# A change to a kernel

A Trainium2 kernel in raw Bass. Each change is traced through the code before it is run; then its result is given, and at the end why.

## The inputs

From the reference program:

~~~python
D_MODEL = 1024
BATCH = 1
SEQ = 256
DEPTH = 2
DEC_BATCH = 8
DEC_SEQ = 1
PAST_LEN = 256
PAGE_SIZE = 128
D_MIX = D_MODEL
HEAD_DIM = 64
GROUP_W = D_MIX // 4
C_A = GROUP_W
CONV_A_W = 31
H_B = GROUP_W // HEAD_DIM
DV_B = HEAD_DIM
DK_B = HEAD_DIM // 2
GLA_RANK = 16
GLA_TAU = 16.0
GLA_CHUNK = 64
C_C = GROUP_W
CONV_C_W = 3
H_D = GROUP_W // HEAD_DIM
DH_D = HEAD_DIM
Q_BLOCK = 128
FORGET_BIAS_INIT = 3.0
D_FF = ((8 * D_MODEL // 3 + 127) // 128) * 128
EPS = 1e-6
NEG_INF = -1e30
OFF_A = 0
N_A = 2 * C_A
OFF_B = OFF_A + N_A
N_B = 2 * H_B * DK_B + 2 * H_B * DV_B + GLA_RANK
OFF_C = OFF_B + N_B
N_C = 3 * C_C
OFF_D = OFF_C + N_C
N_D = 3 * H_D * DH_D + H_D
N_IN = OFF_D + N_D
kernel_name = 'hymba_style_conformer_gla_shortconv_fox_decoder_step'
F32 = jnp.float32
~~~

The reference program's inputs, by name, type and shape:

~~~text
x_prompt: float32 [1, 256, 1024]
x_sample: float32 [8, 1, 1024]
state_conv_a: float32 [2, 8, 30, 256]
state_gla: float32 [2, 8, 4, 32, 64]
state_conv_c: float32 [2, 8, 2, 256]
cache_k: float32 [2, 20, 128, 4, 64]
cache_v: float32 [2, 20, 128, 4, 64]
cache_logf: float32 [2, 20, 128, 4]
page_table: int32 [8, 2]
ffn1_pre_g: float32 [2, 1024]
ffn1_post_g: float32 [2, 1024]
ffn1_w_gate: float32 [2, 1024, 2816]
ffn1_w_up: float32 [2, 1024, 2816]
ffn1_w_down: float32 [2, 2816, 1024]
mix_pre_g: float32 [2, 1024]
mix_post_g: float32 [2, 1024]
w_in: float32 [2, 1024, 2836]
w_out: float32 [2, 1024, 1024]
a_conv_w: float32 [2, 31, 256]
a_conv_b: float32 [2, 256]
a_ln_g: float32 [2, 256]
a_ln_b: float32 [2, 256]
b_gate_w2: float32 [2, 16, 128]
b_gate_b: float32 [2, 128]
b_out_norm_g: float32 [2, 256]
c_conv_w: float32 [2, 3, 256]
d_forget_b: float32 [2, 4]
ffn2_pre_g: float32 [2, 1024]
ffn2_post_g: float32 [2, 1024]
ffn2_w_gate: float32 [2, 1024, 2816]
ffn2_w_up: float32 [2, 1024, 2816]
ffn2_w_down: float32 [2, 2816, 1024]
~~~

## The kernel

This version passes the check below. Parts that the changes do not touch are left out, as marked.

~~~python
from contextlib import ExitStack
import concourse.bass as bass
from concourse import mybir
F32 = mybir.dt.float32
F32R = mybir.dt.float32r
I32 = mybir.dt.int32
ALU = mybir.AluOpType
ACT = mybir.ActivationFunctionType
AX = mybir.AxisListType
P = 128
L = 2
D = 1024
TP, TD = 256, 8
NT = TP + TD
KD = D // P
FF = 2816
KF = FF // P
NPOOL, PAGE, NPAGES = 20, 128, 2
EPS = 1e-6
LN_HALF = -0.6931471805599453
TAPS_A, TAPS_C = 31, 3
H = 4
# ... lines 23 to 29 stand in the diff
ORDER = list(PHASES)
UNITS = 168
GROUP = 3
LEAD = 3
DN_TILES = [8, 8, 6]
PAR = {}
_at = 0
for _n, _w in (("pre", 24), ("post", 24), ("acw", 62), ("acb", 2), ("alg", 2), ("alb", 2), ("ba", 1),
               ("bng", 2), ("ccw", 6), ("bf", 1), ("wa2", P)):
    PAR[_n] = _at
    _at += _w
NPAR = _at
CON = {}
_at = 0
for _n, _w in (("ident", 128), ("ones", TP), ("blk", 128), ("tri", 3 * P), ("lvm", 7 * CH), ("rst", TP),
               ("hv", H * DV), ("hvt", 2 * P), ("sel", H * P), ("heads", 2 * P), ("dec", TD), ("own", 2 * H)):
    CON[_n] = _at
    _at += _w
NCON = _at
LEVELS = [0, 32, 16, 8, 4, 2, 1]
YB, YC, YD, YA = 0, 2, 4, 6
PATTERN = {"gu0": 4, "dn0": 12, "in": 24, "out": 8, "gu1": 4, "dn1": 12}
# ... lines 52 to 59 stand in the diff
    with ExitStack() as ctx:
        def sb(name, shape, dt=F32, scope=ctx):
            return scope.enter_context(nc.sbuf_tensor(name, shape, dt))
        resid = sb("resid", [P, KD, NT])
        hg_hi = sb("hg_hi", [P, KD, NT], F32R)
        hg_lo = sb("hg_lo", [P, KD, NT], F32R)
        yg = sb("yg", [P, KD, NT])
        ymix = yg
        raw = sb("raw", [P, RING, COLS])
        w_hi = sb("w_hi", [P, RING, COLS], F32R)
        w_lo = sb("w_lo", [P, RING, COLS], F32R)
        par_all = sb("par_all", [P, L, NPAR])
        par = sb("par", [P, NPAR])
# ... lines 73 to 90 left out
        proj = sb("proj", [P, 24, NT])
# ... lines 92 to 104 left out
        a_prod = smT_flat[:, 0:2 * TD * TAPS_A].rearrange("p (c b t) -> p c b t", c=2, b=TD)
# ... lines 106 to 111 left out
        sg = sb("sg", [P, 2, NT])
        a_pad = sb("a_pad", [P, 2, TAPS_A - 1 + TP])
# ... lines 114 to 121 left out
        a_dec = sb("a_dec", [P, 2, TD, TAPS_A])
# ... lines 123 to 135 left out
        a_sqr = sg
        lf, cf = y_sq[0:H, 0, :], y_sq[0:H, 1, :]
        ub = [ctx.enter_context(nc.psum_tensor(f"ub{i}", [P, 512], F32)) for i in range(2)]
# ... lines 139 to 145 left out
        taps_sum = ub[3]
        S = {n: ctx.enter_context(nc.semaphore(n)) for n in per}
        landed = [ctx.enter_context(nc.semaphore(f"landed{i}")) for i in range(RING)]
# ... lines 149 to 152 left out
        def sig(name, times=1, n=1):
            tally[name] = tally.get(name, 0) + n * times
            return S[name], n
        def at(l, name, k):
            assert not isinstance(k, int) or k + INIT.get(name, 0) > 0, (name, k)
            return S[name], l * per[name] + k + INIT.get(name, 0)
# ... lines 159 to 163 left out
        def steps(eng, phase, l, body, pattern=4, peel_first=False):
            first, n = PHASES[phase]
            turns = n // pattern
            def turn(i, reps):
                for s in range(pattern):
                    idx, ph, row = i * pattern + s + LEAD, phase, l
                    if reps == 1 and idx >= n:
                        ph, idx = ORDER[(ORDER.index(phase) + 1) % len(ORDER)], idx - n
                        row = l + 1 if phase == "dn1" else l
                    width = DN_TILES[(s + LEAD) % 3] * P if ph.startswith("dn") else COLS
                    if ph.startswith("dn") and ph != phase:
                        width = DN_TILES[idx % 3] * P
                    if ph == "in":
                        width = KD * IN_WIDTH[idx]
# ... lines 178 to 180 left out
                    body(i, s, reps, dict(
                        index=idx, phase=ph, layer=row,
                        weights=ins["w_" + ph], row=row * PHASES[ph][1] + idx, width=width,
                        slot=(s + LEAD) % RING, number=l * UNITS + first + i * pattern + s + LEAD,
                        turn=l * (UNITS // RING) + first // RING + i * (pattern // RING) + (s + LEAD) // RING))
            if peel_first:
                turn(0, 1)
            if turns > 1 + peel_first:
                with eng.Fori(int(peel_first), turns - 1) as i:
# ... lines 190 to 211 stand in the diff
            eng.dma_start(raw[:, lead["slot"], 0:lead["width"]],
                          lead["weights"][bass.ds(row, 1), :, 0:lead["width"]].rearrange("a p c -> p (a c)"))\
               .then_inc(landed[lead["slot"]], 16)
        def round_unit(eng, lead, reps):
            if lead is None:
                return
            w, slot = lead["width"], lead["slot"]
            eng.wait_ge(landed[slot], (lead["turn"] + 1) * 16)
            eng.wait_ge(S["unit_done"], lead["number"] + 1)
            eng.activation(w_hi[:, slot, 0:w], raw[:, slot, 0:w], ACT.Copy).then_inc(*sig("hi_ready", reps))
        def rest_unit(eng, lead, reps):
            if lead is None:
                return
            if pooled(lead["phase"], lead["index"]):
                return
            w, slot = lead["width"], lead["slot"]
# ... lines 228 to 235 stand in the diff
                   .then_inc(*sig("rest_half"))
        def fourth_unit(l, phase):
            first = PHASES[phase][0]
            return dict(index=3, phase=phase, layer=l, width=COLS, slot=3, number=l * UNITS + first + 3, turn=l * (UNITS // RING) + first // RING)
        def final(l, q):
            return q == 2 and l == L - 1
        def first_unit(s):
            return dict(index=s, phase="gu0", layer=0, weights=ins["w_gu0"], row=s, width=COLS, slot=s, number=s, turn=0)
        def multiply_unit(eng, out, slot, x_hi, x_lo, tiles, k0, first, last, reps, ready=None):
            for k in range(tiles):
                if ready:
                    ready(k0 + k)
                a_hi, a_lo = (w[:, slot, k * P:(k + 1) * P] for w in (w_hi, w_lo))
                eng.matmul(out, a_hi, x_hi[:, k0 + k, :], start=(first and k == 0), stop=False)
                eng.matmul(out, a_hi, x_lo[:, k0 + k, :], start=False, stop=False)
                mm = eng.matmul(out, a_lo, x_hi[:, k0 + k, :], start=False, stop=(last and k == tiles - 1))
            mm.then_inc(*sig("unit_done", reps))
        def unit_bank(n):
            return ub[n if n < 4 else n % 2]
        def multiply_first(eng, l, phase, x_hi, x_lo, banks, widths, ready, count):
            for k in range(KD):
# ... lines 257 to 263 stand in the diff
                    out = banks[s][0:m, 0:NT]
                    eng.matmul(out, a_hi, x_hi[:, k, :], start=k == 0, stop=False)
                    eng.matmul(out, a_hi, x_lo[:, k, :], start=False, stop=False)
                    mm = eng.matmul(out, a_lo, x_hi[:, k, :], start=False, stop=k == KD - 1)
                    if k == KD - 1:
                        mm.then_inc(*sig("unit_done"))
        block = ctx.enter_context(nc.Block())
        @block.sync
        def _(sp):
            sp.dma_start(gain0[:, :], ins["gain0"]).then_inc(x_in[0], 16)
            for k in range(KD):
                if k < LEAD:
# ... lines 276 to 278 left out
            sp.dma_start(par_all[:, :, :], ins["par"]).then_inc(setup, 16)
# ... lines 280 to 312 left out
            def store_states(l, part):
                if part == 0:
                    sp.wait_ge(*at(l, "proj", 18))
                    store(l, "kv", proj[:, DKK:DKK + 4, :].rearrange("p a b -> p (a b)"))
                    sp.wait_ge(*at(l, "b_sd", 1))
                    store(l, "sb", st[:, :, :].rearrange("p a b -> p (a b)"))
                if part == 1:
                    sp.wait_ge(*at(l, "a_in", 2))
                    store(l, "sa", a_dec[:, :, :, :].rearrange("p c b t -> p (c b t)"))
                    sp.dma_start(outs["pa"][bass.ds(l, 1)].rearrange("a p c t -> p (a c) t"), a_pad[:, :, TP:TP + TAPS_A - 1])\
                      .then_inc(*sig("stored", n=16))
                if part == 2:
                    sp.wait_ge(*at(l, "b_S", 3))
# ... lines 326 to 346 left out
            for l in range(L):
                for phase in ORDER:
                    def turn(i, s, reps, lead):
                        load_unit(sp, lead, reps)
                        if phase == "dn0":
                            load_past(l, s)
                        if phase == "in":
                            mix(l, s)
                        if phase == "gu1" and isinstance(i, int) and i == 0:
                            store_states(l, s)
                    steps(sp, phase, l, turn, 24 if phase == "dn0" else PATTERN[phase], peel_first=phase == "gu1")
            sp.wait_ge(S["stored"], L * per["stored"] + INIT["stored"])
# ... lines 359 to 363 left out
        def _(pe):
            def feed_forward(l, q):
                f = q // 2
                gu, dn = f"gu{f}", f"dn{f}"
                def gate_up(i, s, reps):
                    t = i * 4 + s
                    pe.wait_ge(S["split_done"], l * UNITS + PHASES[gu][0] + t + 1 + RING)
# ... lines 371 to 382 left out
                def down(i, s, reps):
                    n, part = i * 4 + s // 3, s % 3
                    pe.wait_ge(S["split_done"], l * UNITS + PHASES[dn][0] + i * 12 + s + 1 + RING)
                    if part == 0:
                        pe.wait_ge(*at(l, "y_scaled", q * 8 + n - 1))
                    multiply_unit(pe, ub[s // 3 % 2][:, 0:NT], s % RING, act_hi, act_lo, DN_TILES[part], 8 * part,
# ... lines 389 to 404 left out
            def after(l, **counts):
                pe.wait_ge(setup, 16 * 3)
                for name, k in counts.items():
                    pe.wait_ge(*at(l, name, k))
            def rows(i):
                return slice(CH * i, CH * (i + 1))
            def gla_level(l, i):
                if i == 0:
                    after(l, b_qs=1, proj=4)
                    k_in, q_in = proj[:, BK, :], proj[:, BQ, :]
                else:
                    after(l, b_kt=i)
                    k_in, q_in = qk[:, i % 2, 1, :], qk[:, i % 2, 0, :]
                if i >= 1:
                    after(l, b_msk=i)
                for c in range(4):
                    for h in range(H):
                        r, col = slice(DK * h, DK * (h + 1)), h * 512 + c // 2 * CH
                        mm = pe.matmul(quad[rows(c % 2), col:col + CH], k_in[r, c * CH:(c + 1) * CH], q_in[r, c * CH:(c + 1) * CH],
                                       start=True, stop=True)
                mm.then_inc(*sig("b_sc"))
            def transposes(bank, src, name):
                for g in range(2):
                    for j in range(2):
# ... lines 429 to 435 stand in the diff
                    mm = pe.transpose(mb[3][:, g * P:(g + 1) * P], qk[:, 1, 1, g * P:(g + 1) * P], ident)
                mm.then_inc(*sig("b_kdT"))
            def gla_updates(l):
                after(l, b_vx=2, b_msk=7)
                for j in range(2):
                    mm = pe.matmul(mb[0][:, :], const("hvt", P * 2)[:, j * P:(j + 1) * P], v_diag[:, j * TD:(j + 1) * TD, :], start=j == 0, stop=j == 1)
                mm.then_inc(*sig("b_vb"))
                after(l, b_vt=1, b_kdt=1, b_msk=7)
                for c in range(4):
# ... lines 445 to 447 left out
            def gla_outputs(l):
                after(l, b_S=3, b_kvd=1, b_msk=7, b_qe=1)
# ... lines 450 to 459 left out
                after(l, b_prod=1)
# ... lines 461 to 469 left out
            def conv_sum(l):
                after(l, a_tap=2 * TAPS_A, a_db=1, d_sm=4)
                for c in range(2):
                    mm = pe.matmul(ub[2][:, 0:NT], ones, ymix[:, YA + c, :], start=c == 0, stop=c == 1)
# ... lines 474 to 479 left out
            def fox_scores(l, h):
                after(l, d_qm=2, d_cf=2, proj=16, b_rs=2, b_og=3)
                for out, q0, n in ((fox_bank[h][:, 0:P], 0, P), (fox_bank[h][:, P:3 * P], P, TP)):
                    pe.matmul(out, qm[:, h, q0:q0 + P], proj[:, DKK + h // 2, 0:n], start=True, stop=False)
# ... lines 484 to 536 left out
            def mix(l, n):
                if n == 3:
                    after(l, proj=1)
                    pe.matmul(mb[2][:, 0:NT], par[0:16, PAR["wa2"]:PAR["wa2"] + P], proj[0:16, ALR, :], start=True, stop=True).then_inc(*sig("b_z"))
# ... lines 541 to 559 left out
                if n == 20:
                    decode_back(l)
                    after(l, proj=18, d_sm=4)
                    transposes(mb[2], proj[:, DVV:DVV + 2, :], "d_vT")
# ... lines 564 to 568 left out
                    decode_outputs(l, 1)
                    for h in range(H):
                        fox_transposes(l, h)
                if n == 23:
                    conv_var(l)
                    decode_gather(l)
                    fox_outputs(l)
            def mixer(l):
                multiply_first(pe, l, "in", hg_hi, hg_lo, ub, IN_WIDTH, "hg_ready", 0)
                pe.wait_ge(*at(l, "h_acc", 9))
# ... lines 579 to 585 stand in the diff
                        pe.wait_ge(*at(l, "proj", {4: 1, 5: 2}.get(n, n - 1)))
                    multiply_unit(pe, unit_bank(n)[:, 0:NT], n % RING, hg_hi, hg_lo, KD, 0, True, True, 1)
                    mix(l, n)
                pe.wait_ge(*at(l, "proj", 24))
                pe.wait_ge(*at(l, "d_pt", 4))
                multiply_first(pe, l, "out", ym_hi, ym_lo, ub, [P] * GROUP, "ym_ready", 0)
                for n in range(GROUP, KD):
                    pe.wait_ge(S["split_done"], l * UNITS + PHASES["out"][0] + n + 1 + RING)
                    if n >= 4:
                        pe.wait_ge(*at(l, "y_scaled", 8 + n - 3))
                    multiply_unit(pe, ub[n % 4][:, 0:NT], n % RING, ym_hi, ym_lo, KD, 0, True, True, 1)
# ... lines 597 to 602 left out
        def _(act):
# ... lines 604 to 608 left out
            def output_tile(l, q, n, bank, b, reps):
                act.wait_ge(*at(l, "y_acc", 8 * q + n))
                act.activation(y_sq[:, b, :], bank[:, 0:NT], ACT.Square).then_inc(*sig("y_sq", reps))
                act.activation(yg[:, n, :] if isinstance(n, int) else yg[:, bass.ds(n, 1), :].rearrange("p a c -> p (a c)"),
                               bank[:, 0:NT], ACT.Copy,
                               scale=par[:, PAR["post"] + q * 8 + n:PAR["post"] + q * 8 + n + 1] if isinstance(n, int)
                               else par[:, bass.ds(PAR["post"] + q * 8 + n, 1)]).then_inc(*sig("y_scaled", reps))
# ... lines 616 to 622 left out
            def boundary(l, q):
# ... lines 624 to 629 left out
                for k in range(KD):
                    act.wait_ge(*at(l, "h_ready", 8 * q + k + 1))
                    input_tile(l, q, k, par[:, PAR["pre"] + 8 * q:PAR["pre"] + 8 * q + 8])
            def feed_forward(l, q):
                f = q // 2
                gu, dn = f"gu{f}", f"dn{f}"
                def gate_up(i, s, reps, lead):
# ... lines 637 to 640 left out
                    if isinstance(i, int) and i == 0 and s == 1:
                        input_norm(l, q)
                        act.preload_act_table(ACT.Silu)
                    if s % 2:
                        j, b = i * 2 + s // 2, s // 2
                        act.wait_ge(*at(l, "gu_read", f * 44 + 2 * j + 1))
                        act.activation(silu_s[:, b, :], gate_s[:, b, :], ACT.Silu).then_inc(*sig("silu_ready", reps))
# ... lines 648 to 654 left out
                act.preload_act_table_set("natural_log_exp_and_others")
                def down(i, s, reps, lead):
                    round_unit(act, lead, reps)
                    if s % 3 == 2:
                        n, b = i * 4 + s // 3, s // 3 % 2
                        act.wait_ge(S["unit_done"], l * UNITS + PHASES[dn][0] + i * 12 + s + 1 + RING)
# ... lines 661 to 663 left out
            def after(l, **counts):
                for name, k in counts.items():
                    act.wait_ge(*at(l, name, k))
# ... lines 667 to 674 left out
            def level_decays(l, i):
                after(l, b_D=2 * i if i < 7 else 13)
                if i >= 3:
                    after(l, b_kt=i - 2)
                act.activation(lv[:, 2 + i % 2, :], lv[:, i % 2, :], ACT.Exp, scale=1 / GLA_TAU).then_inc(*sig("b_E"))
            def mix(l, n):
                if n == 4:
                    after(l, b_z=1)
                    softplus(l, soft[:, :], mb[2][:, 0:NT], par[:, PAR["ba"]:PAR["ba"] + 1], "b_sp")
                if n == 2:
                    after(l, proj=2)
                    softplus(l, lft[:, :], proj[0:H, FG, :], par[0:H, PAR["bf"]:PAR["bf"] + 1], "d_sp")
                if n == 4:
# ... lines 688 to 703 stand in the diff
                    act.activation(vtok[:, :, :].rearrange("p a b -> p (a b)"), mb[2][:, :], ACT.Copy).then_inc(*sig("b_vt"))
                    after(l, b_kdT=1)
                    act.activation(kdt[:, :, :].rearrange("p a b -> p (a b)"), mb[3][:, 0:TP], ACT.Copy).then_inc(*sig("b_kdt"))
                if n == 14:
                    after(l, proj=14, d_qz=1)
                    for i in range(2):
                        act.activation(qm[rows(i), i::2, :], proj[rows(i), DQ:DQ + 2, :], ACT.Copy).then_inc(*sig("d_qm"))
                    for j in range(2):
                        for i in range(2):
                            spots = qd[:, 258 * j + i:258 * j + i + 264].rearrange("p (u x) -> p u x", u=2)[:, :, 0:128:32]
                            act.activation(spots[rows(i)], proj[rows(i), DQ + j, TP:NT].rearrange("p (u v) -> p u v", u=2), ACT.Copy)\
                               .then_inc(*sig("d_qd"))
                if n == 16:
                    after(l, b_o=1)
                    o = ymix[:, YB:YB + 2, 0:TP].rearrange("p j (g c t) -> p j g c t", g=2, c=2)
# ... lines 719 to 722 left out
                    act.activation(ymix[:, YB:YB + 2, TP:NT], mb[2][:, 0:16].rearrange("p (b j) -> p j b", j=2), ACT.Copy).then_inc(*sig("b_og"))
                if n == 18:
                    after(l, b_gn=1)
                    for j in range(2):
                        act.activation(o_rs[:, j, :], mb[j][:, 0:NT], ACT.Ln, bias=biases[:, 0:1], scale=1.0 / DV).then_inc(*sig("b_rs"))
                    for j in range(2):
                        after(l, b_rs=j + 1)
                        act.activation(o_rs[:, j, :], o_rs[:, j, :], ACT.Exp, scale=-0.5).then_inc(*sig("b_rs"))
                if n == 17:
                    after(l, b_og=3)
                    act.activation(o_sq[:, :, :], ymix[:, YB:YB + 2, :], ACT.Square).then_inc(*sig("b_osq"))
# ... lines 734 to 746 left out
                if n == 22:
                    round_mixed(l, YB)
                    after(l, a_cen=2)
                    act.activation(a_sqr[:, :, :], ymix[:, YA:YA + 2, :], ACT.Square).then_inc(*sig("a_sq"))
                    for h in range(H):
                        probabilities(l, h)
                if n == 23:
# ... lines 754 to 757 left out
                    act.preload_act_table(ACT.Silu)
                    after(l, d_o=1)
                    act.activation(ymix[:, YD:YD + 2, 0:TP], mb[2][:, :].rearrange("p (a b) -> p a b", a=2), ACT.Copy).then_inc(*sig("d_y"))
                if n == 24:
                    round_mixed(l, YC)
                    after(l, a_nrm=1)
                    for c in range(2):
                        act.activation(ymix[:, YA + c, :], ymix[:, YA + c, :], ACT.Silu, scale=par[:, PAR["alg"] + c:PAR["alg"] + c + 1],
                                       bias=par[:, PAR["alb"] + c:PAR["alb"] + c + 1]).then_inc(*sig("a_y"))
                    round_mixed(l, YD)
                    round_mixed(l, YA)
            def round_mixed(l, first):
                after(l, **{YB: dict(b_y=1), YA: dict(a_y=2), YD: dict(d_y=1, d_dy=1), YC: dict(c_y=1, c_y1=1)}[first])
                for k in (first, first + 1):
                    act.activation(ym_hi[:, k, :], ymix[:, k, :], ACT.Copy).then_inc(*sig("ym_hi"))
# ... lines 773 to 775 left out
            def mixer(l):
# ... lines 777 to 783 left out
                def outp(i, n, reps, lead):
                    round_unit(act, lead, reps)
                    if n == 0:
                        act.preload_act_table_set("natural_log_exp_and_others")
                    act.wait_ge(S["unit_done"], l * UNITS + PHASES["out"][0] + n + 1 + RING)
# ... lines 789 to 792 left out
            act.preload_act_table_set("natural_log_exp_and_others")
            act.wait_ge(started, 4)
            for k in range(KD):
                act.wait_ge(x_in[k], 16 * (1 + (k == 0)))
                if k < LEAD:
                    round_unit(act, first_unit(k), 0)
                act.activation(hg_hi[:, k, :], resid[:, k, :], ACT.Copy, scale=gain0[:, k:k + 1]).then_inc(S["hg_hi"], 1)
                if k >= 2:
                    act.wait_ge(S["h_acc"], k)
                act.activation(h_sq[:, k % 2, :], resid[:, k, :], ACT.Square).then_inc(S["h_sq"], 1)
# ... lines 803 to 808 left out
        def _(dve):
# ... lines 810 to 820 left out
            def boundary(l, q):
# ... lines 822 to 824 left out
                for k in range(KD + 2):
# ... lines 826 to 834 left out
                    if k >= 2:
                        input_rest(l, q, k - 2, par[:, PAR["pre"] + 8 * q:PAR["pre"] + 8 * q + 8])
            def feed_forward(l, q):
                f = q // 2
                gu, dn = f"gu{f}", f"dn{f}"
                def gate_up(i, s, reps, lead):
# ... lines 841 to 844 left out
                    if s % 2:
                        dve.wait_ge(S["unit_done"], l * UNITS + PHASES[gu][0] + i * 4 + s + RING)
# ... lines 847 to 849 left out
                        dve.wait_ge(S["unit_done"], l * UNITS + PHASES[gu][0] + i * 4 + s + 1 + RING)
# ... lines 851 to 856 left out
            def after(l, **counts):
                for name, k in counts.items():
                    dve.wait_ge(*at(l, name, k))
# ... lines 860 to 876 left out
            def level_keys(l, i):
# ... lines 878 to 881 left out
                dve.tensor_tensor(qk[:, i % 2, first:, :], proj[:, BQ + first:BK + 1, 0:TP],
                                  lv[:, 2 + i % 2, :].unsqueeze(1).to_broadcast([P, 2 - first, TP]), ALU.mult).then_inc(*sig("b_kt"))
            def level_mask(l, i):
                after(l, b_sc=i + 1)
                found = quad[:, :].rearrange("p (h x) -> p h x", h=H)[:, :, 0:P].rearrange("p h (g t) -> p g h t", g=2)
                out = scores[:, :].rearrange("p (g h t) -> p g h t", g=2, h=H)
                mask = const("lvm", 7 * CH)[:, i * CH:(i + 1) * CH].unsqueeze(1).unsqueeze(1).to_broadcast([P, 2, H, CH])
                if i == 0:
                    dve.tensor_tensor(out, found, mask, ALU.mult).then_inc(*sig("b_msk"))
                else:
                    dve.copy_predicated(out, mask.bitcast(I32), found).then_inc(*sig("b_msk"))
            def conv_taps(l, first, last):
# ... lines 894 to 906 stand in the diff
                    after(l, d_sp=3, proj=2)
                    log_sigmoid(l, lf[:, :], proj[0:H, FG, :], par[0:H, PAR["bf"]:PAR["bf"] + 1], lft[:, :], "d_lf")
                    after(l, d_lf=2)
# ... lines 910 to 916 stand in the diff
                    dve.tensor_tensor_scan(bc[:, 0:TP], const("rst", TP), la[:, 0:TP], 0.0, ALU.mult, ALU.add).then_inc(*sig("b_bc"))
                    dve.tensor_copy(bc[:, TP:NT], la[:, TP:NT]).then_inc(*sig("b_bc"))
                    after(l, b_bc=2)
                    level_exponents(l, 1)
                if 6 <= n <= 12:
                    level_mask(l, n - 6)
                if 5 <= n <= 11:
# ... lines 924 to 931 stand in the diff
                       .then_inc(*sig("a_in"))
                if n == 12:
                    after(l, proj=12)
                    for j in range(2):
                        dve.tensor_tensor(v_diag[:, j * TD:(j + 1) * TD, :], proj[:, BV + j, TP:NT].unsqueeze(2).to_broadcast([P, TD, DV]),
                                          const("lvm", CH).unsqueeze(1).to_broadcast([P, TD, CH]), ALU.mult).then_inc(*sig("b_vx"))
                if n == 13:
                    after(l, past=PAST, b_eb=1)
                    dve.tensor_tensor(st[:, :, :], st[:, :, :], eb[:, TP:NT].unsqueeze(2).to_broadcast([P, TD, DV]), ALU.mult).then_inc(*sig("b_sde"))
                    dve.tensor_tensor(qe[:, :], proj[:, BQ, 0:TP], eb[:, 0:TP], ALU.mult).then_inc(*sig("b_qe"))
                if n == 14:
                    after(l, b_kv=1, b_vb=1)
                    for c in range(2):
                        dve.tensor_tensor(state[:, c::2, :], (ub[2], mb[1])[c][:, :].rearrange("p (g v) -> p g v", g=2),
                                          const("hv", H * DV).unsqueeze(1).to_broadcast([P, 2, H * DV]), ALU.mult).then_inc(*sig("b_kvm"))
                    dve.tensor_tensor(st_tmp[:, :, :], mb[0][:, :].rearrange("p (b v) -> p b v", v=DV),
                                      proj[:, BK, TP:NT].unsqueeze(2).to_broadcast([P, TD, DV]), ALU.mult).then_inc(*sig("b_kvd"))
                    after(l, b_kvm=2)
                    for c in range(1, 4):
                        if c > 1:
                            after(l, b_S=c - 1)
                        dve.scalar_tensor_tensor(state[:, c, :], state[:, c - 1, :], eb[:, (c + 1) * CH - 1:(c + 1) * CH], state[:, c, :],
                                                 ALU.mult, ALU.add).then_inc(*sig("b_S"))
                    after(l, b_kvd=1, b_sde=1)
                    dve.tensor_tensor(st[:, :, :], st[:, :, :], st_tmp[:, :, :], ALU.add).then_inc(*sig("b_sd"))
                    after(l, b_sd=1)
                    dve.tensor_tensor(st_tmp[:, :, :], st[:, :, :], proj[:, BQ, TP:NT].unsqueeze(2).to_broadcast([P, TD, DV]), ALU.mult)\
                       .then_inc(*sig("b_prod"))
                if n == 16:
# ... lines 961 to 963 left out
                    for i in range(2):
                        r = slice(CH * i, CH * (i + 1))
                        dve.tensor_tensor(spots[r, 0, i, :, :, :], proj[r, DQ:DQ + 2, TP:NT].rearrange("p j (u v) -> p j u v", u=2),
                                          proj[r, DKK:DKK + 2, TP:NT].rearrange("p j (u v) -> p j u v", u=2), ALU.mult).then_inc(*sig("d_pm"))
                if n == 17:
                    after(l, past=PAST, lfn_in=128)
                    dve.tensor_tensor_scan(tail[:, :], const("ones", TP), lfp[:, :], 0.0, ALU.mult, ALU.add).then_inc(*sig("d_ct"))
                    after(l, d_ct=1)
                    dve.tensor_tensor(dstat[:, 0:1], tail[:, TP - 1:TP], lfn[:, :], ALU.add).then_inc(*sig("d_ct"))
                    after(l, d_ct=2)
                    dve.tensor_scalar(tail[:, :], tail[:, :], -1.0, dstat[:, 0:1], ALU.mult, ALU.add).then_inc(*sig("d_ct"))
                if n == 18:
                    after(l, d_dsc=2, d_new=1, d_ct=3)
# ... lines 977 to 980 left out
                    after(l, a_in=2)
                    for c in range(2):
                        dve.tensor_tensor(a_prod[:, c, :, :], a_dec[:, c, :, :],
                                          par[:, PAR["acw"] + c * TAPS_A:PAR["acw"] + (c + 1) * TAPS_A].unsqueeze(1).to_broadcast([P, TD, TAPS_A]),
                                          ALU.mult).then_inc(*sig("a_dp"))
                    after(l, a_dp=2)
                    dve.tensor_reduce(ymix[:, YA:YA + 2, TP:NT], a_prod[:, :, :, :], AX.X, ALU.add).then_inc(*sig("a_dr"))
                    after(l, a_dr=1)
                    dve.tensor_tensor(ymix[:, YA:YA + 2, TP:NT], ymix[:, YA:YA + 2, TP:NT],
                                      par[:, PAR["acb"]:PAR["acb"] + 2].unsqueeze(2).to_broadcast([P, 2, TD]), ALU.add).then_inc(*sig("a_db"))
                if n == 19:
                    after(l, d_dex=1)
                    dve.reciprocal(dstat[:, 3:4], dstat[:, 2:3]).then_inc(*sig("d_dri"))
                    after(l, d_dri=1)
# ... lines 995 to 1002 stand in the diff
                if n == 20:
# ... lines 1004 to 1010 stand in the diff
                    after(l, b_t=2)
                    dve.tensor_tensor(ymix[:, YB:YB + 2, :], ymix[:, YB:YB + 2, :], o_rs[:, :, :], ALU.mult).then_inc(*sig("b_y"))
                if n == 21:
                    short_conv(l, 0)
                if n == 22:
                    after(l, a_sum=1)
                    for c in range(2):
                        dve.scalar_tensor_tensor(ymix[:, YA + c, :], ub[2][:, 0:NT], -1.0 / 256, ymix[:, YA + c, :], ALU.mult, ALU.add)\
                           .then_inc(*sig("a_cen"))
                    after(l, d_dpn=1, proj=18)
                    dve.tensor_tensor(d_tmp[:, :].rearrange("p (j b) -> p j b", j=2), mb[2][:, 0:2 * TD].rearrange("p (j b) -> p j b", j=2),
                                      proj[:, DVV:DVV + 2, TP:NT], ALU.mult).then_inc(*sig("d_dt"))
# ... lines 1023 to 1029 left out
                if n == 24:
                    short_gate(l, 1)
                    after(l, a_rsd=2)
                    dve.tensor_tensor(ymix[:, YA:YA + 2, :], ymix[:, YA:YA + 2, :], a_rs[:, :].unsqueeze(1).to_broadcast([P, 2, NT]), ALU.mult)\
                       .then_inc(*sig("a_nrm"))
                    after(l, d_dg=1)
                    dve.tensor_tensor(ymix[:, YD:YD + 2, TP:NT], mb[3][:, 0:2 * TD].rearrange("p (j b) -> p j b", j=2),
                                      d_tmp[:, :].rearrange("p (j b) -> p j b", j=2), ALU.add).then_inc(*sig("d_dy"))
            def behind(l, n):
                if n in TAPS:
                    conv_taps(l, *TAPS[n])
# ... lines 1041 to 1047 left out
            def short_conv(l, c):
                z, y, name = z_pad[:, c, :], ymix[:, YC + c, :], ("c_z", "c_z1")[c]
                w = [par[:, PAR["ccw"] + c * TAPS_C + t:PAR["ccw"] + c * TAPS_C + t + 1] for t in range(TAPS_C)]
                after(l, b_y=1, proj=20 + 2 * c)
                dve.memset(z[:, 0:2], 0.0).then_inc(*sig(name))
                dve.tensor_tensor(z[:, 2:], proj[:, CC + 2 * c, 0:TP], proj[:, CX + 2 * c, 0:TP], ALU.mult).then_inc(*sig(name))
                dve.tensor_tensor(z_dec[:, c, :, 2], proj[:, CC + 2 * c, TP:NT], proj[:, CX + 2 * c, TP:NT], ALU.mult).then_inc(*sig(name))
# ... lines 1055 to 1063 left out
            def short_gate(l, c):
                y = ymix[:, YC + c, :]
                after(l, proj=23 + c)
                dve.tensor_tensor(y, y, proj[:, CB + c, :], ALU.mult).then_inc(*sig(("c_y", "c_y1")[c]))
            def rest_mixed(l, first):
                for k in (first, first + 1):
                    dve.wait_ge(*at(l, "ym_hi", k + 1))
                    dve.tensor_tensor(ym_lo[:, k, :], ymix[:, k, :], ym_hi[:, k, :].bitcast(F32), ALU.subtract)\
# ... lines 1072 to 1075 left out
            def mixer(l):
                def evacuate(n):
                    m = IN_WIDTH[n]
                    dve.wait_ge(S["unit_done"], l * UNITS + PHASES["in"][0] + n + 1 + RING)
                    dve.tensor_tensor(proj[0:m, n, :], unit_bank(n)[0:m, 0:NT], rs_h[0:m, :], ALU.mult).then_inc(*sig("proj"))
                def inp(i, s, reps, lead):
# ... lines 1082 to 1085 left out
                    if s == 12:
                        after(l, b_sc=7, b_msk=6)
# ... lines 1088 to 1096 left out
                for first in (YC, YD, YA):
# ... lines 1098 to 1103 left out
            for k in range(KD):
                if k < LEAD:
                    rest_unit(dve, first_unit(k), 0)
                dve.wait_ge(S["hg_hi"], k + 1)
                dve.wait_ge(x_in[k], 16 * (1 + (k == 0)))
                dve.scalar_tensor_tensor(hg_lo[:, k, :], resid[:, k, :], gain0[:, k:k + 1], hg_hi[:, k, :].bitcast(F32),
                                         ALU.mult, ALU.subtract).then_inc(S["hg_ready"], 1)
            dve.wait_ge(setup, 16 * 3)
            for l in range(L):
                dve.wait_ge(*at(l, "hg_ready", 0))
                dve.tensor_copy(par[:, :], par_all[:, bass.ds(l, 1), :].rearrange("p a c -> p (a c)")).then_inc(*sig("par_ready"))
# ... lines 1115 to 1118 left out
        def _(pool):
# ... lines 1120 to 1155 left out
            def after(l, **counts):
                for name, k in counts.items():
                    pool.wait_ge(*at(l, name, k))
            def clear_pads(l):
                pool.wait_ge(setup, 16 * 3)
                pool.wait_ge(S["unit_done"], l * UNITS + PHASES["in"][0] + RING)
                after(l, stored=0)
                pool.memset(a_pad[:, :, 0:TAPS_A - 1], 0.0).then_inc(*sig("a_z"))
                pool.memset(qm[:, :, :], 0.0).then_inc(*sig("d_qz"))
            for t, name in ((qd[:, :], started), (pm[:, :], zeroed), (lfp[:, :], S["stored"]), (lfn[:, :], S["stored"])):
                pool.memset(t, 0.0).then_inc(name, 1)
            for n, name in enumerate(("split_done", "unit_done", "gu_read", "y_scaled", "silu_ready", "act_ready", "act_lo", "y_acc", "y_sum", "stored")):
                pool.memset(z_t[:, 0, n:n + 1], 0.0).then_inc(S[name], 1 if name == "stored" else INIT[name])
            pool.memset(h_acc[:, :], 0.0).then_inc(S["h_acc"], 1)
            for k in range(KD):
                pool.wait_ge(S["h_sq"], k + 1)
                pool.wait_ge(S["h_acc"], k + 1)
                pool.tensor_tensor(h_acc[:, :], h_acc[:, :], h_sq[:, k % 2, :], ALU.add).then_inc(S["h_acc"], 1)
# ... lines 1174 to 1181 stand in the diff
OUTS = {"h": (P, KD, NT), "kv": (L, P, 4 * NT), "pf": (L, H, TP), "sf": (L, H * TD, 1), "sb": (L, P, TD * DV), "pc": (L, P, 2, 2),
        "pa": (L, P, 2, TAPS_A - 1), "sa": (L, P, 2 * TD * TAPS_A), "sc": (L, P, 2 * TD * TAPS_C)}
for _h in range(H):
    OUTS[f"pb{_h}"] = (L, DK, DV)
def states_in(a, g):
    import numpy as np
    f = np.ascontiguousarray
    for n, taps in (("a", TAPS_A), ("c", TAPS_C)):
        rows = np.zeros((L, P, 2, TD, taps), np.float32)
# ... lines 1191 to 1197 left out
def results(r):
# ... lines 1199 to 1201 left out
    rows = {n: r["s" + n].reshape(L, P, 2, TD, taps)[..., 1:] for n, taps in (("a", TAPS_A), ("c", TAPS_C))}
# ... lines 1203 to 1214 left out
    assert tally == full, {k: (full.get(k), tally.get(k)) for k in set(full) | set(tally) if full.get(k) != tally.get(k)}
LAST = {"hg_hi": 8, "h_sq": 8, "h_acc": 9, "hg_ready": 8, "z_ready": 4, "h_ready": 4, "hi_ready": LEAD, "split_done": LEAD}
PERS = {
    "past": 304, "keys_in": 256, "stored": 192, "lfn_in": 128, "values_in0": 128, "values_in1": 128, "unit_done":
    168, "h_sum": 3, "y_sum": 3, "b_z": 1, "b_sc": 7, "b_vT": 1, "b_kdT": 1, "b_vb": 1, "b_kv": 1, "d_dsc": 2,
    "b_o": 1, "b_od": 1, "d_new": 1, "d_qd": 4, "d_dpn": 1, "d_dg": 1, "d_dall": 1, "d_sc": 4, "d_vT": 1, "b_gn": 1, "d_dpT": 1, "d_dpv": 2,
    "a_sum": 1, "d_pT": 4, "a_var": 1, "d_o": 1, "hi_ready": 168, "rh_ready": 6, "silu_ready": 44, "act_hi": 44,
    "y_sq": 24, "y_scaled": 24, "ry_ready": 6, "hg_hi": 24, "h_sq": 24, "b_qs": 1, "b_sp": 3, "b_eb": 1, "b_E":
    7, "d_sp": 3, "a_sg": 1, "b_sg": 1, "b_vt": 1, "b_kdt": 1, "d_qm": 2, "b_og": 3, "b_osq": 1,
# ... lines 1224 to 1233 stand in the diff
    import numpy as np
    return np.ascontiguousarray(a.reshape(L, k, P, n, P).transpose(0, 3, 2, 1, 4)).reshape(L * n, P, k * P)
def kernel(**inputs):
    import numpy as np
    import concourse.bacc as _bacc
    from concourse.bass_utils import run_bass_kernel_spmd as _run
    g = {k: np.asarray(v) for k, v in inputs.items()}
    f32 = np.float32
    a = {}
    for f in (0, 1):
        gate, up = (packed(g[f"ffn{f + 1}_w_{n}"], KD, KF) for n in ("gate", "up"))
        gu = np.stack([gate, up], 1).reshape(L * 44, P, COLS)
        a[f"w_gu{f}"] = np.concatenate([gu, np.zeros((LEAD, P, COLS), f32)])
# ... lines 1247 to 1249 left out
    order = {YA: 0, YB: 2, YC: 4, YD: 6}
# ... lines 1251 to 1254 left out
    at = {ALR: off_b + 768, FG: off_d + 768, BQ: off_b, BK: off_b + 128, AV: 0, AV + 1: 128, AG: 256, AG + 1: 384,
          BG: off_b + 512, BG + 1: off_b + 640, BV: off_b + 256, BV + 1: off_b + 384}
    for i in range(6):
        at[DQ + i] = off_d + i * P
    for c in range(2):
        at[CB + c], at[CC + 2 * c], at[CX + 2 * c] = (off_c + (2 * i + c) * P for i in range(3))
# ... lines 1261 to 1267 left out
    par = np.zeros((P, L, NPAR), f32)
    def put(name, x, off=0):
        par[0:x.shape[0], :, PAR[name] + off:PAR[name] + off + x.shape[2]] = x
# ... lines 1271 to 1276 left out
    put("acw", g["a_conv_w"].reshape(L, TAPS_A, 2, P).transpose(3, 0, 2, 1).reshape(P, L, 62))
# ... lines 1278 to 1285 left out
    a["par"] = par
# ... lines 1287 to 1318 left out
~~~

## The check

Each version is built for the chip and then run in the instruction-level simulator with its race detector on. The run must end, and the outputs must be finite and agree with the reference within bounds. A version can fail by a data race, a semaphore race, a deadlock, NaN or inf, wrong values, a read of memory that it has not written, or a refusal by the build. The simulator fills memory that was never written with NaN and refuses most reads of bytes that still belong to an earlier tile.

## Change 1, to the kernel above

~~~diff
--- before.py
+++ after.py
@@ -23,7 +23,7 @@
 DK, DV, CH = 32, 64, 64
 GLA_TAU = 16.0
 COLS = KD * P
-ALR, FG, BQ, BK, AG, BG, AV, BV, DQ, DKK, DVV, CC, CX, CB = 0, 1, 2, 3, 4, 6, 8, 10, 12, 14, 16, 18, 19, 22
+ALR, FG, BQ, BK, AG, AV, BG, BV, DQ, DKK, DVV, CC, CX, CB = 0, 1, 2, 3, 4, 6, 8, 10, 12, 14, 16, 18, 19, 22
 IN_WIDTH = [16, 4] + [P] * 22
 RING = 4
 PHASES = {"gu0": (0, 44), "dn0": (44, 24), "in": (68, 24), "out": (92, 8), "gu1": (100, 44), "dn1": (144, 24)}
@@ -52,8 +52,9 @@
 PAST = 16 * (3 + TD * NPAGES)
 STORES = 12
 WARM = 8
-POOLED = tuple(range(14, 24))
-TAPS = {12: (0, 2), 13: (2, 7), 15: (7, 12), 16: (12, 16), 17: (16, 20), 18: (20, 23), 19: (23, 27), 20: (27, 31)}
+POOLED = [("in", n) for n in range(14, 24)] + [("out", n) for n in range(3)]
+TAPS = {9: (0, 1), 10: (1, 2), 11: (2, 3), 12: (3, 5), 13: (5, 9), 15: (9, 14), 16: (14, 18), 17: (18, 22), 18: (22, 25), 19: (25, 28), 20: (28, 31)}
+TAPS_PSUM = TAPS[12][0]
 INIT = {"split_done": RING, "unit_done": RING, "gu_read": 4, "y_scaled": 2, "silu_ready": 2, "act_ready": 2, "act_lo": 2,
         "hg_hi": 8, "h_sq": 8, "h_acc": 9, "hg_ready": 8, "y_acc": 1, "y_sum": 1, "stored": 3}
 def decoder_kernel(nc, ins, outs, per, tally):
@@ -190,22 +191,20 @@
                     turn(i, turns - 1 - peel_first)
             turn(turns - 1, 1)
         def pooled(phase, idx):
-            return phase == "in" and idx in POOLED
-        def pool_count(idx):
-            return 2 * POOLED.index(idx) + 2
+            return (phase, idx) in POOLED
+        def pool_count(phase, idx):
+            return 2 * POOLED.index((phase, idx)) + 2
         def turn_before(lead):
             if lead["phase"] == "out" and lead["index"] < RING:
                 return "in", lead["index"] + PHASES["in"][1] - RING
             return lead["phase"], lead["index"] - RING
         def pooled_just_before(lead):
-            if lead["phase"] == "out":
-                return len(POOLED) if lead["index"] == 0 else 0
-            return 0
+            return len(POOLED) if lead["phase"] == "out" and lead["index"] == LEAD else 0
         def load_unit(eng, lead, reps):
             if lead is None:
                 return
             if lead["phase"] in ("in", "out") and pooled(*turn_before(lead)):
-                eng.wait_ge(*at(lead["layer"], "rest_half", pool_count(turn_before(lead)[1])))
+                eng.wait_ge(*at(lead["layer"], "rest_half", pool_count(*turn_before(lead))))
             else:
                 eng.wait_ge(S["split_done"], lead["number"] + 1)
             row = lead["row"] if isinstance(lead["row"], int) else eng.snap(lead["row"])
@@ -228,8 +227,8 @@
             eng.wait_ge(S["hi_ready"], lead["number"] + 1)
             eng.tensor_tensor(w_lo[:, slot, 0:w], raw[:, slot, 0:w], w_hi[:, slot, 0:w].bitcast(F32), ALU.subtract)\
                .then_inc(*sig("split_done", reps, 1 + pooled_just_before(lead)))
-        def rest_halves(eng, l, n):
-            eng.wait_ge(S["hi_ready"], l * UNITS + PHASES["in"][0] + n + 1)
+        def rest_halves(eng, l, phase, n):
+            eng.wait_ge(S["hi_ready"], l * UNITS + PHASES[phase][0] + n + 1)
             for half in range(2):
                 part = slice(half * COLS // 2, (half + 1) * COLS // 2)
                 eng.tensor_tensor(w_lo[:, n % RING, part], raw[:, n % RING, part], w_hi[:, n % RING, part].bitcast(F32), ALU.subtract)\
@@ -257,7 +256,10 @@
                 for s in range(GROUP):
                     m = widths[s]
                     if k == 0:
-                        eng.wait_ge(S["split_done"], l * UNITS + PHASES[phase][0] + s + 1 + RING)
+                        if pooled(phase, s):
+                            eng.wait_ge(*at(l, "rest_half", pool_count(phase, s)))
+                        else:
+                            eng.wait_ge(S["split_done"], l * UNITS + PHASES[phase][0] + s + 1 + RING)
                     if s == 0:
                         eng.wait_ge(*at(l, ready, count + k + 1))
                     a_hi, a_lo = (w[:, s, k * m:(k + 1) * m] for w in (w_hi, w_lo))
@@ -429,7 +431,7 @@
                         mm = pe.transpose(bank[:, (2 * g + j) * P:(2 * g + j + 1) * P], src[:, j, g * P:(g + 1) * P], ident)
                 mm.then_inc(*sig(name))
             def gla_tokens(l):
-                after(l, proj=12)
+                after(l, proj=12, b_kt=7)
                 transposes(mb[2], proj[:, BV:BV + 2, :], "b_vT")
                 after(l, b_kt=7)
                 for g in range(2):
@@ -579,7 +581,7 @@
                 pe.matmul(NORM, ones, h_acc[:, :], start=True, stop=True).then_inc(*sig("h_sum"))
                 for n in range(GROUP, 24):
                     if pooled("in", n):
-                        pe.wait_ge(*at(l, "rest_half", pool_count(n)))
+                        pe.wait_ge(*at(l, "rest_half", pool_count("in", n)))
                     else:
                         pe.wait_ge(S["split_done"], l * UNITS + PHASES["in"][0] + n + 1 + RING)
                     if n >= 4:
@@ -688,16 +690,20 @@
                     after(l, proj=3)
                     act.activation(proj[:, BQ, :], proj[:, BQ, :], ACT.Copy, scale=DK ** -0.5).then_inc(*sig("b_qs"))
                 if n == 5:
+                    level_decays(l, 1)
                     after(l, b_bc=2)
                     act.activation(eb[:, :], bc[:, :], ACT.Exp, scale=1 / GLA_TAU).then_inc(*sig("b_eb"))
-                    level_decays(l, 1)
                 if 6 <= n <= 11:
                     level_decays(l, n - 4)
-                if n == 8:
+                if n == 6:
                     act.preload_act_table(ACT.Sigmoid)
-                    after(l, proj=8)
+                    after(l, proj=6)
                     act.activation(proj[:, AG:AG + 2, :], proj[:, AG:AG + 2, :], ACT.Sigmoid).then_inc(*sig("a_sg"))
-                    act.activation(sg[:, :, :], proj[:, BG:BG + 2, :], ACT.Sigmoid).then_inc(*sig("b_sg"))
+                    act.preload_act_table_set("natural_log_exp_and_others")
+                if n == 12:
+                    act.preload_act_table(ACT.Silu)
+                    after(l, proj=10)
+                    act.activation(sg[:, :, :], proj[:, BG:BG + 2, :], ACT.Silu).then_inc(*sig("b_sg"))
                     act.preload_act_table_set("natural_log_exp_and_others")
                 if n == 13:
                     after(l, b_vT=1)
@@ -894,13 +900,15 @@
                 for t in range(first, last):
                     for c in range(2):
                         k = 2 * t + c
-                        y, x, w = taps_sum[:, c * TP:(c + 1) * TP], a_pad[:, c, t:t + TP], par[:, PAR["acw"] + c * TAPS_A + t:PAR["acw"] + c * TAPS_A + t + 1]
+                        early, late = ymix[:, YA + c, 0:TP], taps_sum[:, c * TP:(c + 1) * TP]
+                        y, x, w = early if t <= TAPS_PSUM else late, a_pad[:, c, t:t + TP], par[:, PAR["acw"] + c * TAPS_A + t:PAR["acw"] + c * TAPS_A + t + 1]
                         if t == 0:
-                            after(l, b_msk=7)
                             dve.tensor_scalar(y, x, w, par[:, PAR["acb"] + c:PAR["acb"] + c + 1], ALU.mult, ALU.add).then_inc(*sig("a_tap"))
                         else:
                             after(l, a_tap=k - 1)
-                            out = ymix[:, YA + c, 0:TP] if t == TAPS_A - 1 else y
+                            if t == TAPS_PSUM:
+                                after(l, b_msk=7)
+                            out = late if TAPS_PSUM <= t < TAPS_A - 1 else early
                             dve.scalar_tensor_tensor(out, x, w, y, ALU.mult, ALU.add).then_inc(*sig("a_tap"))
             def mix(l, n):
                 if n == 3:
@@ -910,7 +918,7 @@
                     dve.tensor_tensor_scan(cf[:, 0:TP], const("ones", TP, H), lf[:, 0:TP], 0.0, ALU.mult, ALU.add).then_inc(*sig("d_cf"))
                     after(l, d_cf=1)
                     dve.tensor_scalar(cf[:, 0:TP], cf[:, 0:TP], -8.0, None, ALU.mult).then_inc(*sig("d_cf"))
-                if n == 4:
+                if n == 5:
                     after(l, b_z=1, b_sp=3)
                     log_sigmoid(l, la[:, :], mb[2][:, 0:NT], par[:, PAR["ba"]:PAR["ba"] + 1], soft[:, :], "b_la")
                     after(l, b_la=2)
@@ -924,8 +932,8 @@
                     level_keys(l, n - 4)
                 if 5 <= n <= 10:
                     level_exponents(l, n - 3)
-                if n == 11:
-                    after(l, a_sg=1, a_z=1, proj=10)
+                if n == 8:
+                    after(l, a_sg=1, a_z=1, proj=8)
                     dve.tensor_tensor(a_pad[:, :, TAPS_A - 1:], proj[:, AV:AV + 2, 0:TP], proj[:, AG:AG + 2, 0:TP], ALU.mult).then_inc(*sig("a_in"))
                     after(l, past=PAST)
                     dve.tensor_tensor(a_dec[:, :, :, TAPS_A - 1], proj[:, AV:AV + 2, TP:NT], proj[:, AG:AG + 2, TP:NT], ALU.mult)\
@@ -995,8 +1003,6 @@
                     dve.tensor_scalar(sd[:, :], sd[:, :], dstat[:, 3:4], None, ALU.mult).then_inc(*sig("d_dp"))
                     after(l, d_dp=1)
                     dve.tensor_scalar(p_new[:, :], const("dec", TD), sd[:, TP:TP + 1], None, ALU.mult).then_inc(*sig("d_dp"))
-                    after(l, b_sg=1)
-                    dve.tensor_tensor(sg[:, :, :], sg[:, :, :], proj[:, BG:BG + 2, :], ALU.mult).then_inc(*sig("b_gs"))
                 if n in (19, 20):
                     for h in (2 * (n - 19), 2 * (n - 19) + 1):
                         biased(l, h)
@@ -1004,7 +1010,7 @@
                     after(l, d_sm=4)
                     dve.tensor_reduce(stats[:, 0, 0:H], sm[:, :, 0:P], AX.X, ALU.max, negate=True).then_inc(*sig("d_mx"))
                     dve.tensor_reduce(stats[:, 0, H:2 * H], sm[:, :, P:3 * P], AX.X, ALU.max, negate=True).then_inc(*sig("d_mx"))
-                    after(l, b_rs=4, b_gs=1)
+                    after(l, b_rs=4, b_sg=1)
                     for j in range(2):
                         dve.scalar_tensor_tensor(o_rs[:, j, :], sg[:, j, :], par[:, PAR["bng"] + j:PAR["bng"] + j + 1], o_rs[:, j, :],
                                                  ALU.mult, ALU.mult).then_inc(*sig("b_t"))
@@ -1174,8 +1180,8 @@
             for l in range(L):
                 feed_forward(l, 0)
                 clear_pads(l)
-                for n in POOLED:
-                    rest_halves(pool, l, n)
+                for phase, n in POOLED:
+                    rest_halves(pool, l, phase, n)
                 output_squares(l, 1)
                 input_squares(l, 1)
                 feed_forward(l, 2)
@@ -1224,10 +1230,10 @@
     "d_dex": 1, "d_vt": 1, "d_ptd": 1, "b_rs": 4, "d_ex": 8, "ym_hi": 8, "a_sq": 1, "d_pt": 4, "a_rsd": 2,
     "d_y": 1, "a_y": 2, "split_done": 168, "par_ready": 1, "gu_read": 88, "z_ready": 24, "h_ready": 24,
     "hg_ready": 24, "proj": 24, "b_la": 2, "b_bc": 2, "b_D": 13, "b_kt": 7, "b_msk": 7, "d_lf": 2, "d_cf": 2,
-    "a_tap": 62, "rest_half": 20, "b_kvm": 2, "b_S": 3, "b_kvd": 1, "b_prod": 1, "d_ct": 3, "a_dr": 1, "a_db": 1,
+    "a_tap": 62, "rest_half": 26, "b_kvm": 2, "b_S": 3, "b_kvd": 1, "b_prod": 1, "d_ct": 3, "a_dr": 1, "a_db": 1,
     "d_ds": 2, "d_dmx": 1, "d_sm": 4, "d_dri": 1, "d_dp": 2, "d_mx": 2, "b_t": 2, "b_y": 1, "d_ri": 4, "d_pn": 8, "ym_ready": 8, "a_cen": 2, "a_nrm": 1, "c_z1": 3, "c_t1": 6, "c_y1": 1, "d_dt": 1, "d_dy": 1,
     "act_ready": 44, "act_lo": 44, "y_acc": 24, "h_acc": 27, "a_z": 1, "d_qz": 1, "b_qe": 1,
-    "a_in": 2, "b_vx": 2, "b_sde": 1, "b_gs": 1, "b_sd": 1, "a_dp": 2,
+    "a_in": 2, "b_vx": 2, "b_sde": 1, "b_sd": 1, "a_dp": 2,
     "d_pm": 2, "c_z": 3, "c_t": 6, "c_y": 1
 }
 def packed(a, k, n):
~~~

### Trace

1. Hunks in order.
 - Column order: AV becomes 6 and BG becomes 8 (`proj` rows, weight packing).
 - `POOLED` becomes ("in", 14..23) plus ("out", 0..2). `TAPS` starts at 9, and `TAPS_PSUM` = 3.
 - `pooled`, `pool_count`, `pooled_just_before`, `load_unit`: semaphores `rest_half` and `split_done`, ring `raw`.
 - `rest_halves` takes a phase: `w_lo`, `raw`, `hi_ready`.
 - `multiply_first` waits `rest_half` for pooled units.
 - `gla_tokens` waits `b_kt=7` before writing `mb[2]`. `mixer` gets a renamed call.
 - ACT: `level_decays(l, 1)` before `eb`; sigmoid of AG at n=6; Silu of BG into `sg` at n=12.
 - `conv_taps`: taps 0..2 accumulate in `ymix`, taps 3..29 in `ub[3]`, and the `b_msk=7` wait moves from t=0 to t=3.
 - DVE: `la` block from n=4 to n=5; `a_pad`/`a_dec` writes from n=11 to n=8.
 - `b_gs` product removed, `b_t` waits `b_sg`. Pool loop takes pairs. `rest_half` 26, `b_gs` gone.

2. Column order. `IN_WIDTH` is 16, 4, then P for all, so moving AV and BG changes no width. The printed `at` map in `kernel` is keyed by name (`AV: 0`, `BG: off_b + 512`), so weights follow. AG = 4,5; AV = 6,7; BG = 8,9; BV = 10,11. Closed.

3. Counts of `split_done` in layer 0 beyond the initial 4. gu0 gives 44, dn0 24, in 0..13 give 14: 82. The pooled in 14..23 and out 0..2 give none. Out 3 gives 1 + 13 = 14, total 96 = 92 + 4. Out 4..7 give 4, gu1 44, dn1 24: 168, as `PERS` says. `pooled_just_before` gives the bonus in `rest_unit`, for index 3 of out.

4. Does any wait on `split_done` fall inside the jump? Loads of in 14..17 wait for 83..86, and 82 + 4 = 86 is reached by in 13. Loads of in 18..23 and out 0..3 follow in 14..23 and wait `rest_half` 2..20. Loads of out 4, 5, 6 follow out 0, 1, 2 and wait 22, 24, 26. The load of out 7 waits 100 = 96 + 4, met by out 3. PE waits `rest_half` 22, 24, 26 for the first three out units and 100 for out 3. Closed.

5. Can Pool stall? For out 0 it waits `hi_ready` from ACT, whose `round_unit` waits `unit_done` ≥ 93, meaning in 20 multiplied. In 20 needs `rest_half` 14, which Pool gave earlier. Out 1 and 2 need in 21 and 22, also rested before. `output_squares` comes later. 13 units times 2 halves is 26. Tuple membership with a register index stops at the phase string, since in and out have one turn each. No cycle.

6. `la` at n=5. It reads `mb[2]` after `b_z=1, b_sp=3`, both produced by n=3 and n=4 work on PE and ACT. `level_exponents(l, 1)` follows, then `level_keys(l, 1)` in the same mix needs an exp from ACT n=5, whose `level_decays(l, 1)` wants `b_D=2`. ACT no longer waits `b_bc` first. PE at unit 5 asks only `proj` 2 and at unit 6 `proj` 5, so DVE reaches n=5. The later overwrite of `mb[2]` waits `b_kt=7`, behind `la`. Closed.

7. Gates. AG sigmoid waits `proj=6`, covering rows 4,5. Silu waits `proj=10`, covering rows 8,9. Silu(x) equals sigmoid(x)·x, so dropping the product is right. `sg` is read at n=20 after `b_sg=1`. It is rewritten as `a_sqr` only after `a_cen=2`, which DVE issues after having waited `b_t=2`. Closed.

8. `a_pad` at n=8: waits `a_sg=1, a_z=1, proj=8`; rows 6,7 are AV. Writers and operands are ordered here. The wait on `past` is now earlier; SP issues `load_past` in dn0, which closes it as far as printed.

9. Tap arithmetic. t=0 writes `early`; t=1,2 go early to early; t=3 reads `early`, writes `late`; t=4..29 late to late; t=30 reads `late`, writes `early`. `a_tap=k-1` names the previous tap of the same c: k=2 waits 1, k=6 waits 5, k=60 waits 59. Ranges 0-1-2-3-5-9-14-18-22-25-28-31 leave no gap: 62 increments. `ub[3]` is first written at t=3, n=12, after `b_msk=7`, where the old t=0 stood. Closed.

10. Who orders the tap's read of `a_pad`? The old t=0 waited `b_msk=7`. The seventh mask is issued by DVE at n=12, after the `a_in` writes of n=11, so that wait also covered `a_pad`. The new t=0 at n=9 is a bare `dve.tensor_scalar(y, x, w, ...)` with x = `a_pad[:, c, 0:TP]`. `def conv_taps` is at line 893 and the loop is line 894, so no `a_in` wait stands in front. The explicit `after(l, a_in=2)` on DVE is at n=18.

11. Does another wait between n=8 and t=0 imply it? The n=9 evacuation waits `unit_done` of unit 8; PE gates that on `proj` 7, from n=7. `level_mask(l, 3)` waits `b_sc=4`, and `gla_level(l, 3)` waits `b_kt=3` and `b_msk=3`, both issued before the `a_in` block. `level_keys(l, 5)` uses ACT's fifth exp, which waits `b_D=10`, issued at n=8 before the `a_in` block, and `b_kt=3`. None comes after `a_in`.

12. Left-out lines: the body of `level_exponents` (two `b_D` per level up to level 6) and the start of `behind`. A wait there on a DVE increment issued in n=9 would cover `a_pad`; none is printed. Does program order suffice? The Trainium skill's Vector engine page states that the drain does not make a same-engine read-after-write safe; it measured that one intervening op also removes the staleness, but the detector asks for an ordering, and this kernel waits explicitly for such pairs (`after(l, proj=12)`, `after(l, d_ct=1)`).

13. Weighing. The ring, the counts, the banks and the values close. The remaining fault is t=0 at n=9 reading `a_pad` written at n=8, with its only ordering wait moved to t=3. The likely result is a data race reported on `a_pad`; a pass would need a covering wait in the left-out exponent lines.

Verdict before the run: it fails with a data race (chance of passing: 36 in 100).

### Result

The version failed with a data race.

~~~text
RaceCondition: Single-core race (core 0)
READ(a_pad) without proper synchronization with prior op WRITE(a_pad) which is DVE instruction #193, but this READ is only synchronized with DVE instructions through #192.
Prior Instruction I-11676 : DVE TensorTensor wait:S[proj]>=8 out=[dt.float32@a_pad_set+30:[[572, 128], [286, 2], [1, 256]]] in=[dt.float32@proj_set+1584:[[6336, 128], [264, 2], [1, 256]], dt.float32@proj_set+1056:[[6336, 128], [264, 2], [1, 256]]] op=AluOpType.mult  update:S[a_in]++1
Current Instruction I-11695 : DVE TensorScalarPtr out=[dt.float32@yg_set+1584:[[2112, 128], [1, 256]]] in=[dt.float32@a_pad_set:[[572, 128], [1, 256]], dt.float32@par_set+48:[[254, 128], [1, 1]], dt.float32@par_set+110:[[254, 128], [1, 1]]] op0=AluOpType.mult reverse0=False op1=AluOpType.add reverse1=False apply_transpose=False is_tensor_scalar_addr=False is_scalar_tensor_tensor=False is_tensor_tensor_scan=False negate_second_output=False  update:S[a_tap]++1
~~~

## Trying a fix

Step 10 found this fault. WRITE(a_pad), DVE #193, is the n=8 product that raises `a_in`; the READ is the c=0, t=0 `tensor_scalar`, covered only through #192. The old `b_msk=7` covered it. That tap must wait on `a_in`, as the n=18 decode product does.

~~~diff
--- before.py
+++ after.py
@@ -904,4 +904,5 @@
                         y, x, w = early if t <= TAPS_PSUM else late, a_pad[:, c, t:t + TP], par[:, PAR["acw"] + c * TAPS_A + t:PAR["acw"] + c * TAPS_A + t + 1]
                         if t == 0:
+                            after(l, a_in=2)
                             dve.tensor_scalar(y, x, w, par[:, PAR["acb"] + c:PAR["acb"] + c + 1], ALU.mult, ALU.add).then_inc(*sig("a_tap"))
                         else:
~~~

Both `a_in` increments are issued by DVE at n=8, before the first tap at n=9, so the wait cannot deadlock, and it orders the `a_pad` write before every tap. No total changes. The remaining risk is a second fault that the race hid: the early use of `ymix` rows in left-out code, the moved `la` block, or the `split_done` jump. The traced counts close, so a pass is more likely than not. Chance of passing: 77 in 100.

The patched version passed the check.

The pass confirms that `after(l, a_in=2)` orders the `a_pad` write before tap 0, so the patch cures the fault. The second `a_in` increment belongs to `a_dec`, which the taps do not read, so the wait asks for slightly more than tap 0 needs. Taps 0 to 2 stay ahead of the `b_msk=7` wait, and no part of the change is given up. The patched version was not run on a chip.

## Why change 1 failed

The deciding rule, from the message, is that DVE issue order does not order a read after a write; a completion wait or an explicit drain must cover the writer. Before the change, the seventh mask was issued at n=12, after the `a_in` writes of n=11, so the `b_msk=7` wait in front of t=0 covered `a_pad` as well as the bank.

On a chip, harm is unlikely. The Trainium skill's Vector engine page measured that one intervening DVE op removes same-engine staleness, and at least the `a_dec` product stands between the two. The failing version on a chip: not run.

The trace in hindsight. The verdict of the trace was right. Step 10 decided it, and step 11 showed that the waits it traces at n=9 reach no further than increments issued before the `a_in` block.

Step 12 is false in counting "the start of `behind`" among the left-out lines. `def behind(l, n):`, `if n in TAPS:` and `conv_taps(l, *TAPS[n])` are printed, and nothing stands before them in that function. Its list is also incomplete: lines 878 to 881 of `level_keys` and parts of the DVE's `inp` (lines 1082 to 1085 and 1088 to 1096) are left out as well, so step 13 was too narrow in placing a possible covering wait only in the exponent lines. The doubt about the body of `level_exponents` was fair; the message settles that nothing in any left-out line covers the write. Steps 6 and 8 rest partly on left-out bodies. The patched version passed, so the check found no second fault behind the race.

To carry over. When a wait is moved down a chain because the chain's first steps no longer touch the bank it guarded, list every other operand that the wait also ordered. Here the early taps still read `a_pad`, which the same DVE engine wrote shortly before.
